# A change to a kernel

A Trainium2 kernel in Tile for eight cores. Each change is traced through the code before it is run; then its result is given, and at the end why.

## The inputs

From the reference program:

~~~python
D_MODEL = 1024
BATCH = 1
SEQ = 1024
DEPTH = 1
HEAD_DIM = 64
N_HEADS_DIL = 8
N_HEADS_SB = 8
D_DIL = N_HEADS_DIL * HEAD_DIM
D_SB = N_HEADS_SB * HEAD_DIM
D_MIX = D_DIL + D_SB
DILATION_PATTERNS = ((128, 1), (512, 4), (2048, 16))
SB_BLOCK = 128
N_GROUPS = 4
EXPERTS_PER_GROUP = 8
N_EXPERTS = N_GROUPS * EXPERTS_PER_GROUP
TOP_K = 2
D_FF_EXPERT = D_MODEL // 2
MOE_BLOCK = 128
NORM_EPS = 1e-6
kernel_name = "hymba_dilated_stickbreak_hmoe_block"
_drawn_inputs = setup_float32
def setup_float32(seed: int = 0) -> dict:
    key = jax.random.key(0)
    ks = jax.random.split(key, 16)
    d = D_MODEL
    def nrm(k, shape, std):
        return jax.random.normal(k, shape, jnp.float32) * std
    return {
        "x": nrm(ks[0], (BATCH, SEQ, d), 1.0),
        "c": nrm(ks[1], (BATCH, d), 1.0),
        "w_ada": nrm(ks[2], (DEPTH, d, 6 * d), 0.5 * d ** -0.5),
        "b_ada": nrm(ks[3], (DEPTH, 6 * d), 0.02),
        "g_mix": 1.0 + nrm(ks[4], (DEPTH, d), 0.02),
        "w_in": nrm(ks[5], (DEPTH, d, 3 * D_MIX), d ** -0.5),
        "g_dil_out": 1.0 + nrm(ks[6], (DEPTH, D_DIL), 0.02),
        "g_sb_out": 1.0 + nrm(ks[7], (DEPTH, D_SB), 0.02),
        "w_out": nrm(ks[8], (DEPTH, D_MIX, d), D_MIX ** -0.5),
        "g_ffn": 1.0 + nrm(ks[9], (DEPTH, d), 0.02),
        "w_group": nrm(ks[10], (DEPTH, d, N_GROUPS), d ** -0.5),
        "w_expert": nrm(ks[11], (DEPTH, d, N_EXPERTS), d ** -0.5),
        "w_gate": nrm(ks[12], (DEPTH, N_EXPERTS, d, D_FF_EXPERT), d ** -0.5),
        "w_up": nrm(ks[13], (DEPTH, N_EXPERTS, d, D_FF_EXPERT), d ** -0.5),
        "w_down": nrm(ks[14], (DEPTH, N_EXPERTS, D_FF_EXPERT, d), D_FF_EXPERT ** -0.5),
        "g_final": 1.0 + nrm(ks[15], (d,), 0.02),
    }
def setup_float32(seed=0):
    import zlib
    import numpy as np
    out = dict(_drawn_inputs(seed))
    spreads = {}
    factors = {'g_mix': 6.093, 'g_dil_out': 8.0, 'g_sb_out': 8.0, 'g_ffn': 6.319, 'g_final': 2.863}
    for name, (base, spread) in spreads.items():
        noise = np.random.default_rng([zlib.crc32(name.encode()), seed]).standard_normal(out[name].shape)
        drawn = base * np.exp(spread * noise) if base else spread * noise
        out[name] = __import__('jax').numpy.asarray(drawn.astype(out[name].dtype))
    for name, factor in factors.items():
        out[name] = (out[name] * factor).astype(out[name].dtype)
    return out
def setup_inputs():
    return {k: jnp.asarray(v).astype(jnp.bfloat16) for k, v in setup_float32(0).items()}
~~~

## The kernel

This version passes the check below. Parts that the changes do not touch are left out, as marked.

~~~python
import math
import ml_dtypes
import numpy as np
import concourse.bass as bass
from concourse import mybir
DT = mybir.dt
F32, F32R, BF16, FP16, I32 = DT.float32, DT.float32r, DT.bfloat16, DT.float16, DT.int32
ACTF = mybir.ActivationFunctionType
ALU = mybir.AluOpType
AX = mybir.AxisListType
GROUPS = [list(range(8))]
EPS = 1e-6
# ... lines 13 to 22 left out
def _log_scale():
    best = None
    for k in range(1024, 2048):
# ... lines 26 to 28 left out
        if best is None or err < best[0]:
            best = (err, a, b2, b3)
    return best[1:]
def _tables():
    a, b2, b3 = _log_scale()
    i = np.arange(128)
    dist = (7 - np.arange(8))[None, :, None] * 128 + i[:, None, None] - i[None, None, :]
    count = ((dist >= 0) & (dist <= 128)).astype(int)
    count += (dist >= 0) & (dist <= 512) & (dist % 4 == 0)
    count += (dist >= 0) & (dist % 16 == 0)
    far = np.float16(-30000.0)
    mask = np.select([count == 0, count == 1, count == 2], [far, np.float16(0), b2], b3).astype(np.float16)
    mask = mask.reshape(128, 1024)
    sbmask = np.where(i[None, :] >= i[:, None], far, np.float16(0)).astype(np.float16)
    ident = np.eye(128)
    ident_a = (ident * float(a)).astype(np.float16)
    upper = (i[:, None] < i[None, :]).astype(ml_dtypes.bfloat16)
    slots = np.broadcast_to(np.where(i < CAP, i, -9)[None, :], (128, 128)).astype(ml_dtypes.bfloat16)
    parts = [mask, sbmask, ident_a, upper, slots]
# ... lines 48 to 54 stand in the diff
    for r in range(8):
        for e in range(4):
            sel[r, 4 * r + e, e] = 1
    tok = np.ones((128, 8, 4, 3), np.float32)
    tok[..., 0] = i[:, None, None]
    tok[..., 1] = np.arange(8)[None, :, None]
    return c16.view(ml_dtypes.bfloat16), c32, alibi.astype(ml_dtypes.bfloat16), sel, tok.astype(ml_dtypes.bfloat16), ident.astype(ml_dtypes.bfloat16)
def kernel(tc, ins, outs):
    nc = tc.nc
    c16_np, c32_np, alibi_np, sel_np, tok_np, id_np = _tables()
    c16_d = nc.inline_tensor(c16_np)
    c32_d = nc.inline_tensor(c32_np)
    alibi_d = nc.inline_tensor(alibi_np)
# ... lines 68 to 70 left out
    pid = nc.sync.partition_id()
    h_dram = nc.dram_tensor("h_all", [1024, 1024], BF16)
    y_dram = nc.dram_tensor("y_all", [1152, 1024], BF16)
    with tc.sbuf_pool(name="keep", bufs=1) as kp, tc.psum_pool(name="pz", bufs=2) as pz, tc.psum_pool(name="ps", bufs=1) as ps:
        def wide(name="wide"):
            return pz.tile([128, 1024], F32, name=name, tag="wide")
        def bank(name, tag="acc", dt=F32):
            return ps.tile([128, 2048 // (4 if dt in (F32, F32R) else 2)], dt, name=name, tag=tag, bufs=2 if tag == "tp" else 1)
        def rsqrt(y, ms, t):
            nc.vector.tensor_scalar(t.bitcast(I32), ms.bitcast(I32), 1, None, op0=ALU.logical_shift_right)
            nc.vector.tensor_scalar(y.bitcast(I32), t.bitcast(I32), -1.0, 1597463007.0, op0=ALU.mult, op1=ALU.add)
            for _ in range(3):
                nc.vector.tensor_mul(t, y, y)
                nc.vector.scalar_tensor_tensor(t, t, -0.5, ms, op0=ALU.mult, op1=ALU.mult)
                nc.vector.scalar_tensor_tensor(y, t, 1.5, y, op0=ALU.add, op1=ALU.mult)
        def inv_rms(pool, name, ss, n, width):
            ms = pool.tile([128, width], F32, name=name + "_ms")
            t = pool.tile([128, width], F32, name=name + "_t")
            y = pool.tile([128, width], F32, name=name)
# ... lines 90 to 97 stand in the diff
            nc.sync.dma_start(out=wu[:], in_=ins["w_up"][0, e].rearrange("(t p) f -> p t f", p=128))
            nc.sync.dma_start(out=wd[:], in_=ins["w_down"][0, e].rearrange("(t p) f -> p t f", p=128))
# ... lines 100 to 106 stand in the diff
        upper = c16[:, 1280:1408]
# ... lines 108 to 113 stand in the diff
        nc.vector.memset(ones16[:], 1.0)
        ident_r = kp.tile([128, 128], F32R, name="ident_r")
        ones_r = kp.tile([64, 2], F32R, name="ones_r")
        nc.vector.tensor_copy(ones_r[:], ones32[0:64, 0:2])
        modT = kp.tile([128, 48], F32, name="modT")
        vT = kp.tile([128, 40], F32, name="vT")
        s_ffn = kp.tile([128, 8], F32, name="s_ffn")
        gate_mix = kp.tile([128, 1024], F32, name="gate_mix")
        gate_ffn = kp.tile([128, 1024], BF16, name="gate_ffn")
        x_own = kp.tile([128, 1024], BF16, name="x_own")
        xs1 = kp.tile([128, 1024], F32, name="xs1")
        w_out = kp.tile([128, 8, 1024], BF16, name="w_out")
        wr = kp.tile([128, 8, 36], BF16, name="wr")
        sel = kp.tile([32, 4], F32, name="sel")
        tok = kp.tile([128, 8, 4, 3], BF16, name="tok")
        gfin = kp.tile([128, 1024], BF16, name="gfin")
        wrs = kp.tile([128, 8, 36], F32, name="wrs")
        lb = kp.tile([128, 36], F32, name="lb")
        wta = kp.tile([32, 8, 128], F32, name="wta")
        qk = tc.alloc_tile_pool(name="qkv", bufs=1)
        o_mine = {"s": qk.tile([64, 8, 128], F32, name="o_s", tag="o")}
        qa = {h: qk.tile([128, 1024], BF16, name=f"qa_{h}", tag=f"qa_{h}") for h in "sd"}
        ka = {h: qk.tile([128, 1024], BF16, name=f"ka_{h}", tag=f"ka_{h}") for h in "sd"}
        kb = {h: qk.tile([128, 1024], BF16, name=f"kb_{h}", tag=f"kb_{h}") for h in "sd"}
        qb = {"s": qa["s"], "d": qk.tile([128, 1024], BF16, name="qb_d")}
        vs = qk.tile([128, 8, 128], F32R, name="vs", tag="vs")
        vd = qk.tile([128, 8, 128], F32R, name="vd")
# ... lines 141 to 148 stand in the diff
            wa_src = ins["w_ada"][0].rearrange("(t p) f -> p t f", p=128)
            row = lambda name, p: ins[name][0, :].rearrange("(t p) -> t p", p=p)
            xs = s0.tile([128, 8, 1024], BF16, name="xs")
            x_src = ins["x"][0].rearrange("(t p) d -> p t d", p=128)
            b6 = s0.tile([6, 128], BF16, name="b6")
            nc.sync.dma_start(out=v4[0:8, :], in_=row("c", 128))
            nc.scalar.dma_start(out=ident[:], in_=id_d[:, :])
            nc.sync.dma_start(out=wa[:, 0:4, :], in_=wa_src[:, 0:4, :])
# ... lines 157 to 165 stand in the diff
            nc.gpsimd.memset(qb["d"][64:128, :], 0.0)
            nc.gpsimd.memset(kb["d"][64:128, :], 0.0)
            nc.gpsimd.memset(qb["d"][64:96, :], 1.0)
            nc.sync.dma_start(out=c16[:], in_=c16_d[:, :])
            nc.sync.dma_start(out=v4[16:24, :], in_=row("g_ffn", 128))
# ... lines 171 to 176 stand in the diff
            ce = s0.tile([128, 8], F32, name="ce")
            nc.scalar.activation(ce[:], vT[:, 0:8], ACTF.Sigmoid)
            nc.vector.tensor_mul(ce[:], ce[:], vT[:, 0:8])
            chl = s0.tile([128, 8, 2], BF16, name="chl")
            nc.vector.tensor_copy(chl[:, :, 0], ce[:])
            nc.vector.tensor_sub(chl[:, :, 1], ce[:], chl[:, :, 0])
            mps = bank("mps")
# ... lines 184 to 186 left out
            mine = s0.tile([128, 6], F32, name="mine")
            mview = mps[:, 0:12].rearrange("p (b k) -> p b k", k=2)
            msum = s0.tile([128, 6], F32, name="msum")
            nc.vector.tensor_copy(msum[:], mview[:, :, 0])
            nc.vector.tensor_add(mine[:], mview[:, :, 1], msum[:])
            m6 = bank("m6", "op")
            nc.tensor.transpose(m6[0:6, 0:128], mine[:], ident32)
            mrow = s0.tile([6, 128], F32, name="mrow")
            nc.vector.tensor_add(mrow[:], m6[0:6, 0:128], b6[:])
            mall = s0.tile([6, 8, 128], F32, name="mall")
            with tc.collective(replica_groups=GROUPS, shared_outs=[mall[:]], sems=1) as cc:
# ... lines 198 to 204 stand in the diff
            nc.sync.dma_start(out=wr[:, :, 4:36], in_=ins["w_expert"][0].rearrange("(t p) g -> p t g", p=128))
            experts = [load_expert(kp, 0), load_expert(kp, 1)]
            nc.sync.dma_start(out=sel[:], in_=sel_d[bass.ds(pid, 1), :, :].rearrange("o r k -> (o r) k"))
            nc.sync.dma_start(out=tok[:], in_=tok_d[:, :, :, :])
            nc.sync.dma_start(out=gfin[:], in_=ins["g_final"][:].unsqueeze(0).to_broadcast([128, 1024]))
            mtp = bank("mtp", "op")
# ... lines 211 to 245 stand in the diff
            wl = s1.tile([128, 8, 384], BF16, name="wl")
            wflat = w[:].rearrange("p t j e -> p t (j e)")
# ... lines 248 to 277 stand in the diff
            b = bqk[:, g : g + 1]
            nc.scalar.activation(qa[h][lo, sl], f[lo, :], ACTF.Identity, bias=b[lo])
            nc.scalar.activation(ka[h][hi, sl], f[hi, :], ACTF.Identity, bias=b[hi])
            nc.vector.scalar_tensor_tensor(qa[h][hi, sl], f[lo, :], b[lo], qa[h][lo, sl], op0=ALU.add, op1=ALU.subtract)
# ... lines 282 to 310 stand in the diff
            n = 128 * (i + 1)
            z = wide("z")
            q = slice(128 * i, 128 * i + 128)
            for a in range(0, n, 512):
                b = min(a + 512, n)
                last = b == n
                nc.tensor.matmul(z[:, a:b], qa[head][:, q], ka[head][:, a:b], start=True, stop=False)
                nc.tensor.matmul(z[:, a:b], qb[head][:, q], kb[head][:, a:b], start=False, stop=head == "s" and not last)
                if head == "d":
                    m0 = 128 * (7 - i)
                    nc.tensor.matmul(z[:, a:b], ident_a, mask[:, m0 + a : m0 + b], start=False, stop=True)
                elif last:
                    nc.tensor.matmul(z[:, n - 128 : n], ident_a, sbmask, start=False, stop=True)
            state["z", head, i] = z
        def weights(head, i):
            n = 128 * (i + 1)
            z = state.pop(("z", head, i))
            wt = at.tile([128, 1024], F32R, name="wt", tag="wt", bufs=3)
            if head == "d":
                nm = at.tile([128, 1], F32, name="nm", tag="nm", bufs=4)
                nc.vector.tensor_reduce(nm[:], z[:, 0:n], AX.X, ALU.max, negate=True)
                nc.scalar.activation(wt[:, 0:n], z[:, 0:n], ACTF.Exp, bias=nm[:], accum_out=den[:, i : i + 1])
                nc.vector.reciprocal(den[:, i : i + 1], den[:, i : i + 1])
# ... lines 334 to 357 stand in the diff
            op = state["op", head]
            c = 128 * (i - i0)
            for j in range(i + 1):
                nc.tensor.matmul(op[:, c : c + 128], vv[head][:, j, :], pT[:, j, :], start=j == 0, stop=j == i)
            if i != grp[-1]:
                return
# ... lines 364 to 377 stand in the diff
                (recv,) = cc.sems
                inc = cc.remote_dma_broadcast_einops(dst, src, remote_sem=recv, rearrange="R p S f -> S p R f")
                cc.wait_inc(recv, inc, acquire=[dst])
        def mix_operands(oa, sq, og, oh, ol, g0):
            nc.scalar.activation(sq[:], oa[:], ACTF.Square)
            gain = lambda o: vT[0:64, g0 + o : g0 + 8 : 2].unsqueeze(2).to_broadcast([64, 4, 128])
            nc.vector.tensor_mul(og[0:64], oa[:, 0:8:2, :], gain(0))
            nc.vector.tensor_mul(og[64:128], oa[:, 1:8:2, :], gain(1))
            nc.scalar.copy(oh[:], og[:])
            nc.vector.tensor_sub(ol[:], og[:], oh[:])
        def mix_scale(name, pool, sq, tag):
            sp = bank("sp", tag)
            for r in range(8):
                nc.tensor.matmul(sp[:, 0:2], sq[:, r, :], ones_r[:], start=r == 0, stop=r == 7)
            return inv_rms(pool, name, sp[:, 0:1], 512, 1)
        def project_out(dst, oh, ol, j0, sl):
            for k, oo in enumerate((oh, ol)):
                for j in range(4):
                    nc.tensor.matmul(dst, oo[:, j, :], w_out[:, j0 + j, sl], start=k == 0 and j == 0, stop=k == 1 and j == 3)
# ... lines 397 to 415 left out
        def after_s():
            oa_s = qk.tile([64, 8, 128], F32, name="oa_s", tag="vs")
            exchange(oa_s[:], o_mine["s"][:])
            state["oa_s"] = oa_s
        def stickbreak_half():
            sq_s = at.tile([64, 8, 128], F32R, name="sq_s", tag="kpt", bufs=2)
            og_s = qk.tile([128, 4, 128], F32, name="og_s", tag="qa_s")
            oh_s = qk.tile([128, 4, 128], BF16, name="oh_s", tag="ka_s")
            ol_s = qk.tile([128, 4, 128], BF16, name="ol_s", tag="kb_s")
            mix_operands(state["oa_s"], sq_s, og_s, oh_s, ol_s, 32)
            rs_s = mix_scale("rs_s", at, sq_s, "acc")
            for hf in range(2):
                sl = slice(512 * hf, 512 * hf + 512)
                ys_p = bank("ys_p")
                project_out(ys_p[:], oh_s, ol_s, 4, sl)
                nc.vector.scalar_tensor_tensor(xs1[:, sl], ys_p[:], rs_s[:], gate_mix[:, sl], op0=ALU.mult, op1=ALU.mult)
                nc.vector.tensor_add(xs1[:, sl], xs1[:, sl], x_own[:, sl])
# ... lines 433 to 470 stand in the diff
        og_d = mo.tile([128, 4, 128], F32, name="og_d")
        oh_d = mo.tile([128, 4, 128], BF16, name="oh_d")
        ol_d = mo.tile([128, 4, 128], BF16, name="ol_d")
        mix_operands(oa_d, sq_d, og_d, oh_d, ol_d, 24)
        x1 = xs1
        xt = mo.tile([128, 512], F32, name="xt", bufs=2)
        ss2 = mo.tile([128, 2], F32, name="ss2")
        junk2 = mo.tile([128, 512], F32, name="junk2", bufs=2)
        x1T = mo.tile([128, 8, 128], F32, name="x1T")
        yp1 = wide("yp1")
        for hf in range(2):
            sl = slice(512 * hf, 512 * hf + 512)
            project_out(yp1[:, sl], oh_d, ol_d, 0, sl)
            if hf == 0:
                rs_d = mix_scale("rs_d", mo, sq_d, "op")
            nc.vector.scalar_tensor_tensor(xt[:], yp1[:, sl], rs_d[:], gate_mix[:, sl], op0=ALU.mult, op1=ALU.mult)
            nc.vector.tensor_add(x1[:, sl], xt[:], xs1[:, sl])
            nc.scalar.activation(junk2[:], x1[:, sl], ACTF.Square, accum_out=ss2[:, hf : hf + 1])
            tp = bank("tp", "tp")
            for k in range(4):
                nc.tensor.transpose(tp[:, 128 * k : 128 * k + 128], x1[:, 512 * hf + 128 * k : 512 * hf + 128 * k + 128], ident32)
            nc.scalar.copy(x1T[:, 4 * hf : 4 * hf + 4, :], tp[:].rearrange("p (k q) -> p k q", k=4))
# ... lines 493 to 504 stand in the diff
        lg = mo.tile([128, 36], F32, name="lg")
        nc.vector.scalar_tensor_tensor(lg[:], lp[:, 0:36], r2[:], lb[:], op0=ALU.mult, op1=ALU.add)
        gm = mo.tile([128, 1], F32, name="gm")
        nc.vector.tensor_reduce(gm[:], lg[:, 0:4], AX.X, ALU.max)
# ... lines 509 to 511 left out
        nc.vector.tensor_scalar(ngm[:], gm[:], -1.0, None, op0=ALU.mult)
        nc.scalar.activation(ge[:], lg[:, 0:4], ACTF.Exp, bias=ngm[:], accum_out=gs[:])
        pen = mo.tile([128, 4], F32, name="pen")
        nc.vector.tensor_scalar(pen[:], lg[:, 0:4], gm[:], -1e30, op0=ALU.is_lt, op1=ALU.mult)
        le = mo.tile([128, 32], F32, name="le")
        nc.vector.tensor_tensor(le[:].rearrange("p (g e) -> p g e", g=4), lg[:, 4:36].rearrange("p (g e) -> p g e", g=4), pen[:].unsqueeze(2).to_broadcast([128, 4, 8]), ALU.add)
# ... lines 518 to 520 left out
        nc.vector.tensor_scalar(nm1[:], top[:, 0:1], -1.0, None, op0=ALU.mult)
        e2 = mo.tile([128, 1], F32, name="e2")
        nc.scalar.activation(e2[:], top[:, 1:2], ACTF.Exp, bias=nm1[:])
        ee = mo.tile([128, 32], F32, name="ee")
        nc.scalar.activation(ee[:], le[:], ACTF.Exp, bias=nm1[:])
        den = mo.tile([128, 1], F32, name="den")
        nc.vector.scalar_tensor_tensor(den[:], e2[:], 1.0, gs[:], op0=ALU.add, op1=ALU.mult)
        nc.vector.reciprocal(den[:], den[:])
        wt32 = mo.tile([128, 32], F32, name="wt32")
        nc.vector.scalar_tensor_tensor(wt32[:], le[:], top[:, 1:2], ee[:], op0=ALU.is_ge, op1=ALU.mult)
        nc.vector.tensor_scalar(wt32[:], wt32[:], den[:], None, op0=ALU.mult)
        wtp = bank("wtp", "op")
        nc.tensor.transpose(wtp[0:32, 0:128], wt32[:], ident32)
        wtm = mo.tile([32, 128], F32, name="wtm")
        nc.vector.tensor_copy(wtm[:], wtp[0:32, 0:128])
        warm = mo.tile([1, 1], F32, name="warm")
        nc.scalar.activation(warm[:], wt32[0:1, 0:1], ACTF.Silu)
        with tc.collective(replica_groups=GROUPS, shared_outs=[wta[:]], sems=1) as cc:
# ... lines 539 to 544 stand in the diff
        wp = bank("wp")
        for c in range(8):
            nc.tensor.matmul(wp[:, 4 * c : 4 * c + 4], wta[:, c, :], sel[:], start=True, stop=True)
        info = mo.tile([128, 8, 4, 5], BF16, name="info")
# ... lines 549 to 561 left out
        pp = bank("pp", "op")
# ... lines 563 to 575 left out
        def run_round(pool, most):
            posb = pool.tile([128, 8, 4], BF16, name="posb")
            nc.vector.tensor_copy(posb[:], pos[:])
            for e in range(4):
# ... lines 580 to 586 left out
                row = pool.tile([128, 1], F32, name="row", tag="row", bufs=min(most, 4))
# ... lines 588 to 608 left out
                wg, wu, wd = experts[e]
# ... lines 610 to 620 left out
                for hf in range(2):
                    sl = slice(512 * hf, 512 * hf + 512)
                    yw = bank("yw", "acc")
                    for f in range(4):
                        nc.tensor.matmul(yw[:], hT[:, f, :], wd[:, f, sl], start=f == 0, stop=f == 3)
                    if hf:
                        nc.scalar.activation(y[:, sl], yw[:], ACTF.Copy, scale=wslot[:])
                    else:
                        nc.vector.tensor_scalar(y[:, sl], yw[:], wslot[:], None, op0=ALU.mult)
                nc.gpsimd.indirect_dma_start(out=y_dram[:, :], out_offset=bass.IndirectOffsetOnAxis(ap=dst_row[:], axis=0), in_=y[:], in_offset=None, compute_op=ALU.add)
        run_round(mo, 4)
        n_extra = nc.values_load(extra[0:1, 0:1], min_val=0, max_val=1024 // CAP)
        with tc.If(n_extra > 0):
            with tc.For_i(0, n_extra, 1):
                nc.vector.tensor_scalar(posf, posf, -float(CAP), None, op0=ALU.add)
                with tc.sbuf_pool(name="again", bufs=1) as again:
                    run_round(again, 1)
        yall = mo.tile([128, 8, 1024], BF16, name="yall", tag="big")
        with tc.collective(replica_groups=GROUPS, shared_outs=[yall[:]], shared_ins=[y_dram[:, :]], sems=1) as cc:
            (recv,) = cc.sems
            inc = cc.remote_dma_broadcast_einops(yall[:], y_dram[0:1024, :].rearrange("(s p) f -> p s f", p=128), remote_sem=recv, rearrange="R p S f -> S p R f")
            cc.wait_inc(recv, inc, acquire=[yall[:]], acquire_for_writing=[y_dram[:, :]])
# ... lines 643 to 654 stand in the diff
        nc.vector.tensor_add(ss3s[:], ss3[:, 0:1], ss3[:, 1:2])
        r3 = inv_rms(mo, "r3", ss3s[:], 1024, 1)
        fin = mo.tile([128, 1024], BF16, name="fin")
        nc.vector.scalar_tensor_tensor(fin[:], x2[:], r3[:], gfin[:], op0=ALU.mult, op1=ALU.mult)
        every = mo.tile([128, 8, 1024], BF16, name="every", tag="big")
        with tc.collective(replica_groups=GROUPS, shared_outs=[every[:]], sems=1) as cc:
            (recv,) = cc.sems
            inc = cc.remote_dma_broadcast_einops(every[:], fin[:], remote_sem=recv, repeat="R p f -> S p R f")
            cc.wait_inc(recv, inc, acquire=[every[:]])
        for j in range(4):
            (nc.sync if j % 2 else nc.scalar).dma_start(out=outs[0][0].rearrange("(r p) f -> p r f", p=128)[:, 2 * j : 2 * j + 2, :], in_=every[:, 2 * j : 2 * j + 2, :])
        mo.release()
        ex.release()
~~~

## The check

Each version is built for the chip and then run in the instruction-level simulator with its race detector on. The run must end, and the outputs must be finite and agree with the reference within bounds. A version can fail by a data race, a semaphore race, a deadlock, NaN or inf, wrong values, a read of memory that it has not written, or a refusal by the build. The simulator fills memory that was never written with NaN and refuses most reads of bytes that still belong to an earlier tile. Tile gives a tile its slot at its first write; tiles of one tag take their slots in the order in which the code first writes them, while other ready work may be reordered; a deadlock over slots is found when the kernel is built.

## Change 1, to the kernel above

~~~diff
--- before.py
+++ after.py
@@ -48,7 +48,10 @@
     c16 = np.concatenate([np.ascontiguousarray(t).view(np.uint16) for t in parts], axis=1)
     spare = np.zeros((128, 1), np.float32)
     spare[:, 0] = 1024 + i
-    c32 = np.concatenate([ident.astype(np.float32), spare], axis=1).astype(np.float32)
+    step = np.eye(128, k=1) - ident
+    carry = np.zeros((128, 128))
+    carry[127, 0] = 1
+    c32 = np.concatenate([ident, spare, step, carry], axis=1).astype(np.float32)
     pos = np.arange(1024)
     alibi = np.stack([np.stack([2.0 ** -(r + 1) * (pos // 128) * 128, 2.0 ** -(r + 1) * (pos % 128)]) for r in range(8)])
     sel = np.zeros((8, 32, 4), np.float32)
@@ -90,8 +93,10 @@
             nc.vector.tensor_scalar(ms[:], ss, 1.0 / n, EPS, op0=ALU.mult, op1=ALU.add)
             rsqrt(y[:], ms[:], t[:])
             return y
-        def load_expert(pool, e):
+        def load_expert(pool, e, after=None):
             wg = pool.tile([128, 8, 512], BF16, name=f"wg{e}")
+            if after is not None:
+                nc.gpsimd.tensor_copy(wg[0 : after.shape[0], 0, 0:1], after)
             wu = pool.tile([128, 8, 512], BF16, name=f"wu{e}")
             wd = pool.tile([128, 4, 1024], BF16, name=f"wd{e}")
             nc.sync.dma_start(out=wg[:], in_=ins["w_gate"][0, e].rearrange("(t p) f -> p t f", p=128))
@@ -100,7 +105,7 @@
             return wg, wu, wd
         ident = kp.tile([128, 128], BF16, name="ident")
         c16 = kp.tile([128, c16_np.shape[1]], BF16, name="c16")
-        c32 = kp.tile([128, 129], F32, name="c32")
+        c32 = kp.tile([128, 385], F32, name="c32")
         mask = c16[:, 0:1024].bitcast(FP16)
         sbmask = c16[:, 1024:1152].bitcast(FP16)
         ident_a = c16[:, 1152:1280].bitcast(FP16)
@@ -108,6 +113,7 @@
         slots = c16[:, 1408:1536]
         ident32 = c32[:, 0:128]
         spare = c32[:, 128:129]
+        step, carry = c32[:, 129:257], c32[:, 257:385]
         ones32 = kp.tile([128, 64], F32, name="ones32")
         nc.vector.memset(ones32[:], 1.0)
         ones16 = kp.tile([128, 128], BF16, name="ones16")
@@ -141,8 +147,8 @@
         vv = {"s": vs, "d": vd}
         oa_d = qk.tile([64, 8, 128], F32, name="oa_d")
         pr1 = tc.alloc_tile_pool(name="proj", bufs=1, side="right")
-        with tc.sbuf_pool(name="st0", bufs=1) as s0:
-            s1 = pr1
+        s0 = tc.alloc_tile_pool(name="st0", bufs=1)
+        if True:
             v4 = s0.tile([40, 128], BF16, name="v4")
             nc.vector.memset(v4[:], 0.0)
             wa = s0.tile([128, 8, 768], BF16, name="wa")
@@ -157,9 +163,8 @@
             nc.scalar.dma_start(out=wa[:, 4:8, :], in_=wa_src[:, 4:8, :])
             nc.sync.dma_start(out=c32[:], in_=c32_d[:, :])
             nc.sync.dma_start(out=b6[:], in_=row("b_ada", 128))
+            nc.sync.dma_start(out=v4[8:16, :], in_=row("g_mix", 128))
             nc.scalar.dma_start(out=xs[:, 0:4, :], in_=x_src[:, 0:4, :])
-            nc.sync.dma_start(out=xs[:, 4:8, :], in_=x_src[:, 4:8, :])
-            nc.sync.dma_start(out=v4[8:16, :], in_=row("g_mix", 128))
             w = s0.tile([128, 8, 6, 64], BF16, name="w")
             for j, off in enumerate((1536, 2048, 0, 512, 1024, 2560)):
                 nc.sync.dma_start(out=w[:, :, j, :], in_=ins["w_in"][0, :, bass.ds(pid * 64 + off, 64)].rearrange("(t p) e -> p t e", p=128))
@@ -171,6 +176,17 @@
             nc.sync.dma_start(out=v4[24:32, 0:64], in_=row("g_dil_out", 64))
             nc.sync.dma_start(out=v4[32:40, 0:64], in_=row("g_sb_out", 64))
             nc.sync.dma_start(out=kb["d"][64:66, :], in_=alibi_d[bass.ds(pid, 1), :, :].rearrange("o r k -> (o r) k"))
+            s1 = pr1
+            xT = s1.tile([128, 8, 1024], BF16, name="xT")
+            ss = s0.tile([128, 8], F32, name="ss")
+            junk = s0.tile([128, 1024], BF16, name="junk")
+            def turn(t):
+                xp = bank("xp", "tp", BF16)
+                for k in range(8):
+                    nc.tensor.transpose(xp[:, 128 * k : 128 * k + 128], xs[:, t, 128 * k : 128 * k + 128], ident[:])
+                nc.vector.tensor_copy(xT[:, :, 128 * t : 128 * t + 128], xp[:].rearrange("p (k q) -> p k q", k=8))
+            manual = tc.manual_schedule(engines={mybir.EngineType.PE})
+            manual.__enter__()
             vps = bank("vps", "op", BF16)
             nc.tensor.transpose(vps[:, 0:8], v4[0:8, :], ident[0:8, 0:8])
             nc.vector.tensor_copy(vT[:, 0:8], vps[:, 0:8])
@@ -198,7 +214,21 @@
                 (recv,) = cc.sems
                 inc = cc.remote_dma_broadcast_einops(mall[:], mrow[:], remote_sem=recv, repeat="R p f -> S p R f")
                 cc.wait_inc(recv, inc, acquire=[mall[:]])
-            nc.vector.tensor_copy(w_out[0:6, 0, 0:1], mall[:, 0, 0:1])
+            nc.gpsimd.tensor_copy(xs[0:6, 4, 0:1], mrow[:, 0:1])
+            nc.sync.dma_start(out=xs[:, 4:8, :], in_=x_src[:, 4:8, :])
+            nc.vector.tensor_copy(ident_r[:], ident32)
+            vps1 = bank("vps1", "acc", BF16)
+            nc.tensor.transpose(vps1[:, 0:16], v4[0:16, :], ident[0:16, 0:16])
+            nc.vector.tensor_copy(vT[:, 8:16], vps1[:, 8:16])
+            for t in range(4):
+                turn(t)
+                nc.scalar.activation(junk[:], xs[:, t, :], ACTF.Square, accum_out=ss[:, t : t + 1])
+            nc.gpsimd.tensor_copy(w_out[0:6, 0, 0:1], mall[:, 0, 0:1])
+            nc.sync.dma_start(out=c16[:], in_=c16_d[:, :])
+            nc.sync.dma_start(out=kb["d"][64:66, :], in_=alibi_d[bass.ds(pid, 1), :, :].rearrange("o r k -> (o r) k"))
+            nc.sync.dma_start(out=v4[16:24, :], in_=row("g_ffn", 128))
+            nc.sync.dma_start(out=v4[24:32, 0:64], in_=row("g_dil_out", 64))
+            nc.sync.dma_start(out=v4[32:40, 0:64], in_=row("g_sb_out", 64))
             nc.sync.dma_start(out=w_out[:], in_=ins["w_out"][0].rearrange("(j p) d -> p j d", p=128))
             nc.sync.dma_start(out=x_own[:], in_=ins["x"][0, bass.ds(pid * 128, 128), :])
             nc.sync.dma_start(out=wr[:, :, 0:4], in_=ins["w_group"][0].rearrange("(t p) g -> p t g", p=128))
@@ -211,35 +241,6 @@
             for r in range(8):
                 nc.tensor.transpose(mtp[:, 6 * r : 6 * r + 6], mall[:, r, :], ident32[0:6, 0:6])
             nc.vector.tensor_copy(modT[:], mtp[:, 0:48])
-            vps1 = bank("vps1", "acc", BF16)
-            nc.tensor.transpose(vps1[:, 0:16], v4[0:16, :], ident[0:16, 0:16])
-            nc.vector.tensor_copy(vT[:, 8:16], vps1[:, 8:16])
-            vps2 = bank("vps2", "acc", BF16)
-            nc.tensor.transpose(vps2[:, 0:40], v4[:], ident[0:40, 0:40])
-            nc.vector.tensor_copy(vT[:, 16:40], vps2[:, 16:40])
-            nc.vector.tensor_copy(ident_r[:], ident32)
-            xT = s1.tile([128, 8, 1024], BF16, name="xT")
-            ss = s0.tile([128, 8], F32, name="ss")
-            junk = s0.tile([128, 1024], BF16, name="junk")
-            for t in range(8):
-                nc.scalar.activation(junk[:], xs[:, t, :], ACTF.Square, accum_out=ss[:, t : t + 1])
-                xp = bank("xp", "tp", BF16)
-                for k in range(8):
-                    nc.tensor.transpose(xp[:, 128 * k : 128 * k + 128], xs[:, t, 128 * k : 128 * k + 128], ident)
-                nc.vector.tensor_copy(xT[:, :, 128 * t : 128 * t + 128], xp[:].rearrange("p (k q) -> p k q", k=8))
-            rstd = inv_rms(s1, "rstd", ss[:], 1024, 8)
-            rtp = bank("rtp", "op")
-            nc.tensor.transpose(rtp[0:8, 0:128], rstd[:], ident32)
-            rrow = s0.tile([8, 128], F32, name="rrow")
-            nc.vector.tensor_copy(rrow[:], rtp[0:8, 0:128])
-            half = s0.tile([128, 1], F32, name="half")
-            nc.gpsimd.memset(half[:], 1.0)
-            nc.gpsimd.memset(half[0:64, :], 0.125)
-            rb = wide("rb")
-            for t in range(8):
-                nc.tensor.matmul(rb[:, 128 * t : 128 * t + 128], ident32[0:8, t : t + 1].to_broadcast([8, 128]), rrow[:], start=True, stop=True)
-            rbc = s1.tile([128, 1024], F32, name="rbc")
-            nc.vector.tensor_scalar(rbc[:], rb[:], half[:], None, op0=ALU.mult)
             s_mix = s0.tile([128, 8], F32, name="s_mix")
             nc.vector.scalar_tensor_tensor(s_mix[:], modT[:, 8:16], 1.0, vT[:, 8:16], op0=ALU.add, op1=ALU.mult)
             wh = s1.tile([128, 8, 384], BF16, name="wh")
@@ -248,30 +249,20 @@
             for t in range(8):
                 nc.scalar.activation(wh[:, t, :], wflat[:, t, :], ACTF.Copy, scale=s_mix[:, t : t + 1])
                 nc.vector.scalar_tensor_tensor(wl[:, t, :], wflat[:, t, :], s_mix[:, t : t + 1], wh[:, t, :], op0=ALU.mult, op1=ALU.subtract)
-            shl = s0.tile([128, 8, 2], BF16, name="shl")
-            nc.vector.tensor_copy(shl[:, :, 0], modT[:, 0:8])
-            nc.vector.tensor_sub(shl[:, :, 1], modT[:, 0:8], shl[:, :, 0])
-            bps = bank("bps")
-            for g in range(2):
-                for t in range(8):
-                    nc.tensor.matmul(bps[:, 2 * g : 2 * g + 2], wflat[:, t, 128 * g : 128 * g + 128], shl[:, t, :], start=t == 0, stop=t == 7)
+            rbc = s1.tile([128, 1024], F32, name="rbc")
             bqk = s1.tile([128, 2], F32, name="bqk")
-            bsum = s0.tile([128, 2], F32, name="bsum")
-            bview = bps[:, 0:4].rearrange("p (g k) -> p g k", k=2)
-            nc.vector.tensor_copy(bsum[:], bview[:, :, 0])
-            nc.vector.tensor_add(bqk[:], bview[:, :, 1], bsum[:])
-            nc.vector.tensor_scalar(bqk[:], bqk[:], half[:], None, op0=ALU.mult)
-            bvp = bank("bvp", "op")
-            for t in range(8):
-                for k in range(2):
-                    nc.tensor.matmul(bvp[:, 0:128], shl[:, t, k : k + 1].to_broadcast([128, 128]), wflat[:, t, 256:384], start=t == 0 and k == 0, stop=t == 7 and k == 1)
             bv = s1.tile([128, 128], F32, name="bv")
-            nc.vector.tensor_copy(bv[:], bvp[:, 0:128])
-        def project(g, h, hf, qp):
-            sl = slice(512 * hf, 512 * hf + 512)
+            rstd = s1.tile([128, 8], F32, name="rstd")
+            half = s0.tile([128, 1], F32, name="half")
+            nc.gpsimd.memset(half[:], 1.0)
+            nc.gpsimd.memset(half[0:64, :], 0.125)
+        def contract(g, hf, qp):
             for t in range(8):
                 for k, ww in enumerate((wh, wl)):
-                    nc.tensor.matmul(qp, ww[:, t, 128 * g : 128 * g + 128], xT[:, t, sl], start=t == 0 and k == 0, stop=t == 7 and k == 1)
+                    nc.tensor.matmul(qp, ww[:, t, 128 * g : 128 * g + 128], xT[:, t, 512 * hf : 512 * hf + 512], start=t == 0 and k == 0, stop=t == 7 and k == 1)
+                    yield
+        def evict(g, h, hf, qp):
+            sl = slice(512 * hf, 512 * hf + 512)
             f = pr1.tile([128, 512], F32, name="qkf", tag="qkf", bufs=2)
             nc.vector.tensor_mul(f[:], qp, rbc[:, sl])
             lo, hi = slice(0, 64), slice(64, 128)
@@ -282,29 +273,90 @@
             if h == "s":
                 nc.vector.scalar_tensor_tensor(kb[h][hi, sl], f[hi, :], b[hi], ka[h][hi, sl], op0=ALU.add, op1=ALU.subtract)
                 nc.vector.tensor_copy(kb[h][lo, sl], kb[h][hi, sl])
+                nc.vector.tensor_copy(ka[h][lo, sl], ka[h][hi, sl])
             else:
                 nc.vector.scalar_tensor_tensor(kb[h][lo, sl], f[hi, :], b[hi], ka[h][hi, sl], op0=ALU.add, op1=ALU.subtract)
-                nc.vector.tensor_copy(qb[h][lo, sl], qa[h][lo, sl])
-            nc.vector.tensor_copy(ka[h][lo, sl], ka[h][hi, sl])
+                nc.gpsimd.tensor_copy(qb[h][lo, sl], qa[h][lo, sl])
+                nc.gpsimd.tensor_copy(ka[h][lo, sl], ka[h][hi, sl])
+        def norms(hf):
+            tt = slice(4 * hf, 4 * hf + 4)
+            ms = s0.tile([128, 4], F32, name="ms", tag="ms", bufs=2)
+            mt = s0.tile([128, 4], F32, name="mt", tag="mt", bufs=2)
+            nc.vector.tensor_scalar(ms[:], ss[:, tt], 1.0 / 1024, EPS, op0=ALU.mult, op1=ALU.add)
+            rsqrt(rstd[:, tt], ms[:], mt[:])
+            rtp = bank("rtp", "op")
+            nc.tensor.transpose(rtp[0:4, 0:128], rstd[:, tt], ident32)
+            rrow = s0.tile([4, 128], F32, name="rrow", tag="rrow", bufs=2)
+            nc.vector.tensor_copy(rrow[:], rtp[0:4, 0:128])
+            rb = bank("rb")
+            for t in range(4):
+                nc.tensor.matmul(rb[:, 128 * t : 128 * t + 128], ident32[0:4, t : t + 1].to_broadcast([4, 128]), rrow[:], start=True, stop=True)
+            nc.vector.tensor_scalar(rbc[:, 512 * hf : 512 * hf + 512], rb[:], half[:], None, op0=ALU.mult)
+        def biases():
+            shl = s0.tile([128, 8, 2], BF16, name="shl")
+            nc.vector.tensor_copy(shl[:, :, 0], modT[:, 0:8])
+            nc.vector.tensor_sub(shl[:, :, 1], modT[:, 0:8], shl[:, :, 0])
+            bps = bank("bps", "op")
+            for g in range(2):
+                for t in range(8):
+                    nc.tensor.matmul(bps[:, 2 * g : 2 * g + 2], wflat[:, t, 128 * g : 128 * g + 128], shl[:, t, :], start=t == 0, stop=t == 7)
+            bsum = s0.tile([128, 2], F32, name="bsum")
+            bview = bps[:, 0:4].rearrange("p (g k) -> p g k", k=2)
+            nc.vector.tensor_copy(bsum[:], bview[:, :, 0])
+            nc.vector.tensor_add(bqk[:], bview[:, :, 1], bsum[:])
+            nc.vector.tensor_scalar(bqk[:], bqk[:], half[:], None, op0=ALU.mult)
+            bvp = bank("bvp", "op")
+            for t in range(8):
+                for k in range(2):
+                    nc.tensor.matmul(bvp[:, 0:128], shl[:, t, k : k + 1].to_broadcast([128, 128]), wflat[:, t, 256:384], start=t == 0 and k == 0, stop=t == 7 and k == 1)
+            nc.vector.tensor_copy(bv[:], bvp[:, 0:128])
         qp = wide("qp")
+        for _ in contract(0, 0, qp[:, 0:512]):
+            pass
+        norms(0)
+        biases()
+        evict(0, "s", 0, qp[:, 0:512])
+        for t in range(4, 8):
+            turn(t)
+            nc.scalar.activation(junk[:], xs[:, t, :], ACTF.Square, accum_out=ss[:, t : t + 1])
+        for _ in contract(0, 1, qp[:, 512:1024]):
+            pass
+        norms(1)
+        evict(0, "s", 1, qp[:, 512:1024])
+        vp = wide("vp")
+        vlast = qk.tile([64, 8], F32, name="vlast")
+        vf = pr1.tile([128, 8, 128], F32, name="vf")
         for hf in range(2):
-            project(0, "s", hf, qp[:, 512 * hf : 512 * hf + 512])
-        vp = wide("vp")
-        for hf in range(2):
+            tt = slice(4 * hf, 4 * hf + 4)
             for t in range(4 * hf, 4 * hf + 4):
                 for k in range(8):
                     nc.tensor.matmul(vp[:, 128 * t : 128 * t + 128], xT[:, k, 128 * t : 128 * t + 128], wh[:, k, 256:384], start=k == 0, stop=False)
                     nc.tensor.matmul(vp[:, 128 * t : 128 * t + 128], xT[:, k, 128 * t : 128 * t + 128], wl[:, k, 256:384], start=False, stop=k == 7)
-            vf = pr1.tile([128, 4, 128], F32, name="vf", tag="vf", bufs=2)
-            for t in range(4):
-                c = 4 * hf + t
-                nc.vector.scalar_tensor_tensor(vf[:, t, :], vp[:, 128 * c : 128 * c + 128], rstd[:, c : c + 1], bv[:], op0=ALU.mult, op1=ALU.add)
+                nc.vector.scalar_tensor_tensor(vf[:, t, :], vp[:, 128 * t : 128 * t + 128], rstd[:, t : t + 1], bv[:], op0=ALU.mult, op1=ALU.add)
+            nc.scalar.copy(vd[:, tt, 64:128], vf[:, tt, 0:64])
+            nc.gpsimd.tensor_sub(vd[:, tt, 0:64], vf[:, tt, 0:64], vd[:, tt, 64:128].bitcast(F32))
+        def steps(hf):
             tt = slice(4 * hf, 4 * hf + 4)
-            nc.scalar.copy(vs[:, tt, 64:128], vf[:, :, 64:128])
-            nc.vector.tensor_sub(vs[:, tt, 0:64], vf[:, :, 64:128], vs[:, tt, 64:128].bitcast(F32))
-            nc.scalar.copy(vd[:, tt, 64:128], vf[:, :, 0:64])
-            nc.gpsimd.tensor_sub(vd[:, tt, 0:64], vf[:, :, 0:64], vd[:, tt, 64:128].bitcast(F32))
+            dv = bank("dv")
+            nc.tensor.matmul(dv[:, 0:256], step, vf[:, tt, 64:128], start=True, stop=False)
+            first = 0 if hf else 1
+            nc.tensor.matmul(dv[:, 64 * first : 256], carry, vf[:, 4 * hf + first - 1 : 4 * hf + 3, 64:128], start=False, stop=True)
+            dvv = dv[:, 0:256].rearrange("p (t e) -> p t e", t=4)
+            nc.scalar.copy(vs[:, tt, 64:128], dvv)
+            nc.vector.tensor_sub(vs[:, tt, 0:64], dvv, vs[:, tt, 64:128].bitcast(F32))
+        def ends():
+            vl = bank("vl", "op")
+            for t in range(8):
+                nc.tensor.matmul(vl[0:64, t : t + 1], vf[:, t, 64:128], ident32[:, 127:128], start=True, stop=True)
+            nc.vector.tensor_copy(vlast[:], vl[0:64, 0:8])
+        steps(0)
+        steps(1)
+        ends()
+        s0.release()
         at = tc.alloc_tile_pool(name="att", bufs=1)
+        zero16 = at.tile([128, 1024], BF16, name="zero16", tag="otmp", bufs=2)
+        nc.gpsimd.memset(zero16[:], 0.0)
+        nc.sync.dma_start(out=y_dram[:, :].rearrange("(t p) d -> p t d", p=128), in_=zero16[:].unsqueeze(1).to_broadcast([128, 9, 1024]))
         den = at.tile([128, 8], F32, name="den_d")
         state = {}
         def scores(head, i):
@@ -334,24 +386,24 @@
             else:
                 kpt = at.tile([128, 1024], F32, name="kpt", tag="kpt", bufs=2)
                 nc.scalar.activation(kpt[:, 0:n], z[:, 0:n], ACTF.Sigmoid, scale=-1.0)
-                pr = at.tile([128, 1032], F32, name="pr", tag="pr", bufs=2)
-                nc.gpsimd.memset(pr[:, n : n + 1], 1.0)
-                nc.vector.tensor_tensor_scan(pr[:, 0:n][:, ::-1], kpt[:, 0:n][:, ::-1], kpt[:, 0:n][:, ::-1], 1.0, ALU.mult, ALU.min)
-                nc.gpsimd.tensor_tensor(wt[:, 0:n], pr[:, 1 : n + 1], pr[:, 0:n], ALU.subtract)
+                nc.vector.tensor_tensor_scan(wt[:, 0:n][:, ::-1], kpt[:, 0:n][:, ::-1], kpt[:, 0:n][:, ::-1], 1.0, ALU.mult, ALU.min)
             state["w", head, i] = wt
-        def values(head, i, grp):
+        def flip(head, i):
             wt = state.pop(("w", head, i))
-            pT = at.tile([128, 8, 128], F32R, name="pT", tag="pT", bufs=2)
+            pT = at.tile([128, 8, 128], F32R, name="pT", tag="pT", bufs=3)
             for k0 in range(0, i + 1, 4):
                 kn = min(4, i + 1 - k0)
                 tp = bank("tp", "tp")
                 for k in range(kn):
                     nc.tensor.matmul(tp[:, 128 * k : 128 * k + 128], wt[:, 128 * (k0 + k) : 128 * (k0 + k) + 128], ident_r[:], start=True, stop=True)
                 src = tp[:, 0 : 128 * kn].rearrange("p (k q) -> p k q", k=kn)
-                if (head == "s") == (k0 == 0):
+                if head == "d" and k0 == 0:
                     nc.vector.tensor_copy(pT[:, k0 : k0 + kn, :], src)
                 else:
                     nc.scalar.copy(pT[:, k0 : k0 + kn, :], src)
+            state["p", head, i] = pT
+        def values(head, i, grp):
+            pT = state.pop(("p", head, i))
             i0, m = min(grp), len(grp)
             if i == grp[0]:
                 state["op", head] = bank("op", "op")
@@ -364,14 +416,17 @@
             n = 128 * m
             dst = o_mine[head][:, i0 : i0 + m, :].rearrange("p s q -> p (s q)")
             tmp = at.tile([64, 512], F32, name="otmp", tag="otmp", bufs=2)
-            nc.scalar.copy(tmp[:, 0:n], op[64:128, 0:n])
             if head == "d":
+                nc.scalar.copy(tmp[:, 0:n], op[64:128, 0:n])
                 rd = bank("rd")
                 for k in range(m):
                     nc.tensor.matmul(rd[0:64, 128 * k : 128 * k + 128], den[:, i0 + k : i0 + k + 1].to_broadcast([128, 64]), ident32, start=True, stop=True)
                 nc.vector.tensor_add(tmp[:, 0:n], op[0:64, 0:n], tmp[:, 0:n])
                 nc.vector.tensor_mul(dst, rd[0:64, 0:n], tmp[:, 0:n])
             else:
+                for k in range(m):
+                    sl = slice(128 * k, 128 * k + 128)
+                    nc.scalar.activation(tmp[:, sl], op[64:128, sl], ACTF.Identity, bias=vlast[:, i0 + k : i0 + k + 1])
                 nc.vector.tensor_add(dst, op[0:64, 0:n], tmp[:, 0:n])
         def exchange(dst, src):
             with tc.collective(replica_groups=GROUPS, shared_outs=[dst], sems=1) as cc:
@@ -433,38 +488,41 @@
         def project_d():
             for hf in range(2):
                 qp2 = bank("qp2")
-                project(1, "d", hf, qp2[:])
+                yield from contract(1, hf, qp2[:])
+                evict(1, "d", hf, qp2[:])
         def prefetch():
             pr1.release()
             ex = tc.alloc_tile_pool(name="ex", bufs=1, side="right")
-            experts.extend([load_expert(ex, 2), load_expert(ex, 3)])
-            zero16 = at.tile([128, 1024], BF16, name="zero16", tag="otmp", bufs=2)
-            nc.gpsimd.memset(zero16[:], 0.0)
-            nc.sync.dma_start(out=y_dram[:, :].rearrange("(t p) d -> p t d", p=128), in_=zero16[:].unsqueeze(1).to_broadcast([128, 9, 1024]))
+            for e in (2, 3):
+                experts.append(load_expert(ex, e, state["oa_s"][:, 0, 0:1]))
             return ex
         groups = {"s": ([0, 1, 2, 3], [4, 5, 6, 7]), "d": ([7, 6, 5, 4], [3, 2], [1, 0])}
         order = [(h, i, g) for h in "sd" for g in groups[h] for i in g]
         ex = None
+        filler = project_d()
         scores(*order[0][:2])
         scores(*order[1][:2])
+        weights(*order[0][:2])
         for b, (h, i, g) in enumerate(order):
-            weights(h, i)
-            if b == 5:
-                project_d()
-            if b + 2 < len(order):
+            if b + 1 < len(order):
+                weights(*order[b + 1][:2])
+            if b + 2 < len(order) and h == "s":
                 scores(*order[b + 2][:2])
-            if b > 0:
-                values(*order[b - 1])
-            if b == 8:
+            flip(h, i)
+            if b + 2 < len(order) and h == "d":
+                scores(*order[b + 2][:2])
+            for _ in range(6):
+                next(filler, None)
+            values(h, i, g)
+            if b == 7:
                 after_s()
                 o_mine["d"] = qk.tile([64, 8, 128], F32, name="o_d", tag="o")
                 ex = prefetch()
             if b == 9:
                 gate_rows()
-            if b == 12:
-                stickbreak_half()
-        values(*order[-1])
         exchange(oa_d[:], o_mine["d"][:])
+        stickbreak_half()
+        manual.__exit__(None, None, None)
         at.release()
         mo = tc.alloc_tile_pool(name="cst", bufs=1)
         sq_d = mo.tile([64, 8, 128], F32R, name="sq_d")
@@ -493,12 +551,6 @@
         ss2s = mo.tile([128, 1], F32, name="ss2s")
         nc.vector.tensor_add(ss2s[:], ss2[:, 0:1], ss2[:, 1:2])
         r2 = inv_rms(mo, "r2", ss2s[:], 1024, 1)
-        xn = mo.tile([128, 1024], BF16, name="xn")
-        nc.vector.tensor_scalar(xn[:], x1[:], r2[:], None, op0=ALU.mult)
-        with tc.collective(replica_groups=GROUPS, shared_outs=[h_dram[:, :]], sems=1) as cc:
-            (recv,) = cc.sems
-            inc = cc.remote_dma_broadcast_einops(h_dram[:, :], xn[:], remote_sem=recv, repeat="R p f -> S (R p) f")
-            cc.wait_inc(recv, inc, acquire=[h_dram[:, :]])
         lp = bank("lp")
         for t in range(8):
             nc.tensor.matmul(lp[:, 0:36], x1T[:, t, :], wrs[:, t, :], start=t == 0, stop=t == 7)
@@ -539,6 +591,13 @@
             (recv,) = cc.sems
             inc = cc.remote_dma_broadcast_einops(wta[:], wtm[:], remote_sem=recv, repeat="R p f -> S p R f")
             cc.wait_inc(recv, inc, acquire=[wta[:]])
+        xn = mo.tile([128, 1024], BF16, name="xn")
+        nc.vector.tensor_copy(xn[0:32, 0:1], wtm[:, 0:1])
+        nc.vector.tensor_scalar(xn[:], x1[:], r2[:], None, op0=ALU.mult)
+        with tc.collective(replica_groups=GROUPS, shared_outs=[h_dram[:, :]], sems=1) as cc:
+            (recv,) = cc.sems
+            inc = cc.remote_dma_broadcast_einops(h_dram[:, :], xn[:], remote_sem=recv, repeat="R p f -> S (R p) f")
+            cc.wait_inc(recv, inc, acquire=[h_dram[:, :]])
         mo.release()
         qk.release()
         mo = tc.alloc_tile_pool(name="moe", bufs=1)
@@ -643,12 +702,11 @@
         x2 = mo.tile([128, 1024], F32, name="x2")
         ss3 = mo.tile([128, 2], F32, name="ss3")
         sq3 = mo.tile([128, 512], BF16, name="sq3")
-        ysum = wide("ysum")
         for hf in range(2):
             sl = slice(512 * hf, 512 * hf + 512)
-            for r in range(8):
-                nc.tensor.matmul(ysum[:, sl], ident[:], yall[:, r, sl], start=r == 0, stop=r == 7)
-            nc.vector.tensor_mul(x2[:, sl], ysum[:, sl], gate_ffn[:, sl])
+            for n in (4, 2, 1):
+                nc.vector.tensor_add(yall[:, 0:n, sl], yall[:, 0:n, sl], yall[:, n : 2 * n, sl])
+            nc.vector.tensor_mul(x2[:, sl], yall[:, 0, sl], gate_ffn[:, sl])
             nc.vector.tensor_add(x2[:, sl], x2[:, sl], x1[:, sl])
             nc.scalar.activation(sq3[:], x2[:, sl], ACTF.Square, accum_out=ss3[:, hf : hf + 1])
         ss3s = mo.tile([128, 1], F32, name="ss3s")
~~~

### Trace

1. The diff's hunks in order.
- Tables: `c32` grows from 129 to 385 columns, with `step` and `carry`.
- `load_expert` gains `after`, a one-column Pool write into `wg`.
- `st0` becomes a manually released pool.
- `xs[:, 4:8]` loads later; the `g_mix` row of `v4` loads earlier.
- `turn`, and a PE manual schedule, are added before `vps`.
- After the `mall` collective: the late `xs` load, `vps1`, four turns, and DMAs of `c16`, `kb["d"]` and `v4` rows 16 to 39.
- The old block with `vps1`, `vps2`, `ident_r`, the eight turns, `rstd` and `rb` goes.
- `project` splits into `contract`/`evict`; `norms`, `biases`, `steps` and `ends` are new; `vf` becomes one tile.
- Stick-breaking drops `pr` and its subtraction; `flip` splits off `values`; `vlast` is added as a bias.
- The block loop is reordered with a filler; `stickbreak_half` follows the last exchange.
- The `h_dram` broadcast moves after `wta`; the `ysum` matmuls become VectorE adds.

2. `step = np.eye(128, k=1) - ident` has +1 at row r, column r+1. With `lhsT.T @ rhs`, output row c is v[c-1] − v[c]. `carry[127, 0] = 1` adds row 127 of the preceding block to row 0. For hf=0, `first` is 1: columns 64:256 receive `vf[:, 0:3]`. For hf=1, `first` is 0: columns 0:256 receive `vf[:, 3:7]`. The old weights P[j+1] − P[j], summed by parts, give ΣP[j](v[j−1] − v[j]) plus v[n−1], since the old `pr[:, n]` was 1. `vlast` column i is row 127 of block i, through `ident32[:, 127:128]`. The algebra holds at i=0, 4 and 7.

3. Do the accumulating matmuls in `dv` keep has_written right? `start=True` covers columns 0:256 of the bank and the second matmul adds on a subset of them. The Trainium skill's PSUM page says a matmul without the first flag adds where the bit is set, which it is on every one of those columns. That group is sound.

4. Late `xs` load: `nc.gpsimd.tensor_copy(xs[0:6, 4, 0:1], mrow[:, 0:1])` precedes the DMA over the same bytes, a write-after-write that Tile orders. Both operands are in SBUF, so Pool may touch them. Turns 0 to 3 read `xs[:, 0:4]`, loaded by the two earlier context lines; turns 4 to 7 come after the late DMA. The `wg` gate reads `oa_s[:, 0, 0:1]`, 64 rows, set by `after_s` just before `prefetch`.

5. Filler against `pr1.release()`: `contract` yields 16 times per half, 32 in all, and the 33rd `next` ends the generator. Six per trip gives 30 after b=4 and 36 after b=5. The first "d" scores are order[8], issued at b=6, after both `evict` calls. The release is at b=7. `rbc`, `bqk`, `wh`, `wl` and `xT` are all dead by then. `half`, `ss`, `w` and `junk` in `st0` are last used before `s0.release()`.

6. PSUM order on PE: two `wide` slots. At b=0 `scores` 0 and 1 hold both; `weights` 0 and 1 come before `scores` 2, which takes the slot freed by `weights` 0. At b=6 `weights` 7 precedes `scores` 8. The `acc` slot passes through `rb`, `dv` and `qp2`, each evicted on another engine before the next is written; `qp2` spans trips 0 to 2, and `rd` for "d" appears only from b=11. No cycle is visible. The `gate_rows` body is left out.

7. `flip` with `pT` at bufs=3 and `wt` at bufs=3: at trip b, `wt` b and b+1 are live, so the third slot is spare. `zero16` shares tag `otmp` at 2048 bytes, equal to 512 F32, and its DMA into `y_dram` precedes any expert scatter.

8. `yall` tree: n=4, 2, 1 adds blocks 4:8 into 0:4, 2:4 into 0:2, 1 into 0. Input and output overlap only exactly, and sources lie apart. Sums round to bf16, but with `TOP_K` of 2 at most two cores give a nonzero part per token, so the added rounding is small.

9. Removed block, name by name: who now writes each? `ident_r` is re-added; `vps1` is re-added for `vT[:, 8:16]`; `xT`, `ss`, `rstd`, `rbc`, `half`, `bqk` and `bv` are re-added. `vps2` wrote `nc.vector.tensor_copy(vT[:, 16:40], vps2[:, 16:40])`, from a transpose of all 40 rows of `v4`. Is it re-added? The plus lines after the `mall` collective load `v4[16:24, :]`, `v4[24:32, 0:64]` and `v4[32:40, 0:64]` but no plus line transposes them. `biases`, `norms`, `steps` and `ends` never name `vT`. The remaining printed writes to `vT` cover columns 0:8 and 8:16 only.

10. The three `v4` loads, `c16` and `kb["d"]` are also still loaded at the old place, since those lines are diff context. The duplicates rewrite the same bytes with the same data, ordered as write-after-write; this costs time alone.

11. Are columns 16:40 read? `mix_operands` has `gain = lambda o: vT[0:64, g0 + o : g0 + 8 : 2]`, with g0=32 from `stickbreak_half` and g0=24 for the dilated half. Both calls remain. `vT` is `kp.tile([128, 40], F32, name="vT")`, with no memset printed. So `nc.vector.tensor_mul(og[0:64], oa[:, 0:8:2, :], gain(0))` reads bytes that no printed line writes. Columns 16:24 (`g_ffn`) may be read even earlier in `gate_rows`; its lines are left out and unchanged. Those unseen lines would have to hold a second transpose of `v4` to close this, which the passing kernel had no need of, as it held `vps2`.

12. Ranking: the duplicates, gates and reordered loop show no fault. The unwritten `vT[:, 16:40]` is certain on every schedule by the printed lines. It is met at the latest in `stickbreak_half`, as a read of never-written SBUF filled with NaN, before any output is formed. The forecast is a failure by a read of unwritten memory, with NaN in the outputs as its consequence.

Verdict before the run: it reads memory that it has not written, or goes out of bounds (chance of passing: 8 in 100).

### Result

The version read memory that it had not written, or went out of bounds.

~~~text
concourse.bass_interp.WorkerFailure: Worker process crashed during simulation: 1 (exit code 1), 2 (exit code 1), 3 (exit code 1), 4 (exit code 1), 5 (exit code 1), 6 (exit code 1), 7 (exit code 1), 8 (exit code 1)
Worker 1 raised RuntimeError: Attempt to read data for sbuf tensor vT_122 (id: 14) accessed memory that's uninitialized
(The other workers' errors are in this exception's `raised`, and on stderr.)
~~~

## Trying a fix

Steps 9 and 11 found this fault: `vT_122` in worker 1's line is `vT`, whose columns 16:40 lost their only printed writer with `vps2`. The message gives no columns. The pair goes back behind `modT`, ahead of every former reader and inside `v4`'s life.

~~~diff
--- before.py
+++ after.py
@@ -242,4 +242,7 @@
                 nc.tensor.transpose(mtp[:, 6 * r : 6 * r + 6], mall[:, r, :], ident32[0:6, 0:6])
             nc.vector.tensor_copy(modT[:], mtp[:, 0:48])
+            vps2 = bank("vps2", "acc", BF16)
+            nc.tensor.transpose(vps2[:, 0:40], v4[:], ident[0:40, 0:40])
+            nc.vector.tensor_copy(vT[:, 16:40], vps2[:, 16:40])
             s_mix = s0.tile([128, 8], F32, name="s_mix")
             nc.vector.scalar_tensor_tensor(s_mix[:], modT[:, 8:16], 1.0, vT[:, 8:16], op0=ALU.add, op1=ALU.mult)
~~~

All 40 columns of `vT` are then written before their readers. `vps2` takes the single `acc` slot after `vps1` is copied out and frees it before `rb`, so no slot cycle appears, and no SBUF is added. PE waits in its manual order for the `v4` loads, none of which waits for later PE work. The remaining risk is a second fault in the reordered block loop or the left-out `gate_rows` that the crash hid. Chance of passing: 86 in 100.

The patched version passed the check.

The run confirms that the restored `vps2` pair closes the read of unwritten `vT` and that the check finds no second fault (the patched version was not run on a chip). This is a cure: the gains reach `vT[:, 16:40]`. No part of the change is given up, but PE, in its manual order, now waits for `v4`'s rows before `contract` starts. The pair could also stand in `biases`, before `s0.release()`.

## Why change 1 failed

The deciding rule, that a version can fail by a read of memory that it has not written, comes from the check's statement. Before the change `vps2` protected these columns: it carried the rows that the DMAs put into `v4` over into `vT`. Those DMAs still run in the failing version, so a filled `v4` says nothing about `vT`.

The fault does not belong to the simulator alone (no chip was run): no printed line puts the gains into these columns, so `gain` would multiply the head outputs by bytes that the kernel never wrote.

The trace in hindsight. The forecast was right, by the right cause. Step 9 decided it, by going through names of the removed block and asking who now writes them; step 11 found the readers. Four phrases in other steps are false, none of them deciding. Step 4 has `xs[:, 0:4]` loaded by two context lines; one line loads it, on `nc.scalar`. Step 6 ends `qp2` at trip 2; that is the first `qp2` tile, and a second takes the `acc` slot from trip 2 to trip 5, still before `rd` at b=11. Step 10 calls all the kept loads diff context; those of `c16` and `v4[16:24, :]` are unchanged lines outside the hunks, so its conclusion stands. Step 12 adds NaN in the outputs; the run stopped at the read, so no output was formed. The result settles the doubt in step 11 about a second transpose in left-out lines: none covers the bytes read. Steps 6 and 11 leaned on the unseen `gate_rows`. The patched version keeps the double loads of step 10.

To carry over. When a change takes out a block and re-adds its parts elsewhere, list every tile range the block wrote and find the new writer of each; a load that is kept or doubled, as of `v4` here, does not show that the step after it survived.
